# Opening of the non-channel stages: where the first weight halves are stored, when the second half-norm runs, and when its inverse root is computed

A Trainium2 kernel in Tile, reviewed for correctness before it was run.

## The reference

~~~python
import jax, jax.numpy as jnp
from jax import lax
import numpy as np
D_MODEL = 1024
BATCH = 1
SEQ = 512
DEPTH = 2
N_MIXERS = 2
FOURIER_GROUPS = 4
FOURIER_GROUP_DIM = D_MODEL // FOURIER_GROUPS
RET_HEADS = 4
RET_QK_DIM = D_MODEL // RET_HEADS
RET_V_DIM = 2 * RET_QK_DIM
RET_CHUNK = 128
ROPE_BASE = 10000.0
D_FF = -(-8 * D_MODEL // (3 * 256)) * 256
EPS = 1e-6
kernel_name = "hybrid_fourier_retention_adaln_encoder"
def rmsnorm(x, g):
    xf = x.astype(jnp.float32)
    y = xf * lax.rsqrt(jnp.mean(xf * xf, axis=-1, keepdims=True) + EPS)
    return (y * g.astype(jnp.float32)).astype(x.dtype)
def modulate(h, shift, scale):
    return h * (1.0 + scale[:, None, :]) + shift[:, None, :]
def fourier_mixer(h, w_o):
    B, S, D = h.shape
    hg = h.astype(jnp.float32).reshape(B, S, FOURIER_GROUPS, FOURIER_GROUP_DIM)
    f = jnp.fft.fftn(hg, axes=(1, 3), norm="ortho").real.astype(h.dtype)
    return f.reshape(B, S, D) @ w_o
def rotary(x, pos):
    half = x.shape[-1] // 2
    inv_freq = ROPE_BASE ** (-jnp.arange(half, dtype=jnp.float32) / half)
    ang = pos[:, None] * inv_freq[None, :]
    cos, sin = jnp.cos(ang), jnp.sin(ang)
    x1, x2 = x[..., :half], x[..., half:]
    return jnp.concatenate([x1 * cos - x2 * sin, x1 * sin + x2 * cos], axis=-1)
def chunk_retention(q, k, v, log_gamma, inclusive):
    B, H, S, dk = q.shape
    dv = v.shape[-1]
    C = RET_CHUNK
    N = S // C
    to_chunks = lambda a: jnp.moveaxis(a.reshape(B, H, N, C, a.shape[-1]), 2, 0)
    qc, kc, vc = to_chunks(q), to_chunks(k), to_chunks(v)
    t = jnp.arange(C)
    diff = t[:, None] - t[None, :]
    mask = (diff >= 0) if inclusive else (diff > 0)
    lg = log_gamma.astype(jnp.float32)[:, None, None]
    dmask = jnp.where(mask, jnp.exp(jnp.where(mask, diff, 0).astype(jnp.float32) * lg), 0.0)
    tf = t.astype(jnp.float32)[None, :, None]
    q_decay = jnp.exp((tf + 1.0) * lg)
    k_decay = jnp.exp((C - 1.0 - tf) * lg)
    chunk_decay = jnp.exp(C * lg)
    def step(R, xs):
        qb, kb, vb = xs
        scores = jnp.einsum('bhtd,bhsd->bhts', qb, kb) * dmask
        inner = jnp.einsum('bhts,bhsv->bhtv', scores, vb)
        cross = jnp.einsum('bhtd,bhdv->bhtv', qb, R) * q_decay
        R = R * chunk_decay + jnp.einsum('bhsd,bhsv->bhdv', kb * k_decay, vb)
        return R, inner + cross
    R0 = jnp.zeros((B, H, dk, dv), jnp.float32)
    _, out = lax.scan(step, R0, (qc, kc, vc))
    return jnp.moveaxis(out, 0, 2).reshape(B, H, S, dv)
def retention_mixer(h, w_in, w_out, log_g_fwd, log_g_bwd):
    B, S, _ = h.shape
    H, dk, dv = RET_HEADS, RET_QK_DIM, RET_V_DIM
    proj = h @ w_in
    q, k, v, g = jnp.split(proj, [H * dk, 2 * H * dk, 2 * H * dk + H * dv], axis=-1)
    heads = lambda a, d: a.astype(jnp.float32).reshape(B, S, H, d).transpose(0, 2, 1, 3)
    pos = jnp.arange(S, dtype=jnp.float32)
    q = rotary(heads(q, dk), pos)
    k = rotary(heads(k, dk), pos) * (dk ** -0.5)
    v = heads(v, dv)
    y_fwd = chunk_retention(q, k, v, log_g_fwd, True)
    flip = lambda a: jnp.flip(a, axis=2)
    y_bwd = flip(chunk_retention(flip(q), flip(k), flip(v), log_g_bwd, False))
    y = y_fwd + y_bwd
    mu = jnp.mean(y, axis=-1, keepdims=True)
    var = jnp.mean(jnp.square(y - mu), axis=-1, keepdims=True)
    y = (y - mu) * lax.rsqrt(var + EPS)
    y = y.transpose(0, 2, 1, 3).reshape(B, S, H * dv).astype(h.dtype)
    return (jax.nn.silu(g) * y) @ w_out
def swiglu(h, w_in, w_out):
    gate, up = jnp.split(h @ w_in, 2, axis=-1)
    return (jax.nn.silu(gate) * up) @ w_out
def setup_inputs(seed: int = 0) -> dict:
    key = jax.random.key(seed)
    ks = jax.random.split(key, 14)
    D, F = D_MODEL, D_FF
    n_four = len(range(0, DEPTH, N_MIXERS))
    n_ret = len(range(1, DEPTH, N_MIXERS))
    ret_in_w = 2 * RET_HEADS * RET_QK_DIM + 2 * RET_HEADS * RET_V_DIM
    ret_v_w = RET_HEADS * RET_V_DIM
    nrm = lambda k, shape, s: jax.random.normal(k, shape, jnp.float32) * s
    return {
        "x": nrm(ks[0], (BATCH, SEQ, D), 1.0),
        "c": nrm(ks[1], (BATCH, D), 1.0),
        "w_ada": nrm(ks[2], (DEPTH, D, 6 * D), 0.5 * D ** -0.5),
        "b_ada": nrm(ks[3], (DEPTH, 6 * D), 0.01),
        "norm_mix_g": 1.0 + nrm(ks[4], (DEPTH, D), 0.02),
        "norm_ffn_g": 1.0 + nrm(ks[5], (DEPTH, D), 0.02),
        "w_fourier_out": nrm(ks[6], (n_four, D, D), D ** -0.5),
        "w_ret_in": nrm(ks[7], (n_ret, D, ret_in_w), D ** -0.5),
        "w_ret_out": nrm(ks[8], (n_ret, ret_v_w, D), ret_v_w ** -0.5),
        "w_ffn_in": nrm(ks[9], (DEPTH, D, 2 * F), D ** -0.5),
        "w_ffn_out": nrm(ks[10], (DEPTH, F, D), F ** -0.5),
        "final_norm_g": 1.0 + nrm(ks[11], (D,), 0.02),
        "w_ada_final": nrm(ks[12], (D, 2 * D), 0.5 * D ** -0.5),
        "b_ada_final": nrm(ks[13], (2 * D,), 0.01),
    }
def reference(x, c, w_ada, b_ada, norm_mix_g, norm_ffn_g, w_fourier_out, w_ret_in, w_ret_out,
              w_ffn_in, w_ffn_out, final_norm_g, w_ada_final, b_ada_final):
    hidx = jnp.arange(RET_HEADS, dtype=jnp.float32)
    log_g_fwd = jnp.log1p(-jnp.exp2(-5.0 - hidx))
    log_g_bwd = jnp.flip(log_g_fwd)
    c_act = jax.nn.silu(c)
    for i in range(DEPTH):
        mod = c_act @ w_ada[i] + b_ada[i]
        sh1, sc1, g1, sh2, sc2, g2 = jnp.split(mod, 6, axis=-1)
        h = modulate(rmsnorm(x, norm_mix_g[i]), sh1, sc1)
        j = i // N_MIXERS
        if i % N_MIXERS == 0:
            m = fourier_mixer(h, w_fourier_out[j])
        else:
            m = retention_mixer(h, w_ret_in[j], w_ret_out[j], log_g_fwd, log_g_bwd)
        x = x + g1[:, None, :] * m
        h = modulate(rmsnorm(x, norm_ffn_g[i]), sh2, sc2)
        x = x + g2[:, None, :] * swiglu(h, w_ffn_in[i], w_ffn_out[i])
    shf, scf = jnp.split(c_act @ w_ada_final + b_ada_final, 2, axis=-1)
    return modulate(rmsnorm(x, final_norm_g), shf, scf)
_drawn_inputs = setup_inputs
def setup_inputs(seed=0):
    import zlib
    import numpy as np
    out = dict(_drawn_inputs(seed))
    spreads = {}
    factors = {'b_ada': 3.445,
     'norm_mix_g': 6.683,
     'norm_ffn_g': 6.915,
     'final_norm_g': 2.977,
     'b_ada_final': 4.284}
    for name, (base, spread) in spreads.items():
        noise = np.random.default_rng([zlib.crc32(name.encode()), seed]).standard_normal(out[name].shape)
        drawn = base * np.exp(spread * noise) if base else spread * noise
        out[name] = __import__('jax').numpy.asarray(drawn.astype(out[name].dtype))
    for name, factor in factors.items():
        out[name] = (out[name] * factor).astype(out[name].dtype)
    return out
~~~

## The kernel before

This version passed the check below.

Parts that the change does not touch are left out, as marked.

~~~python
import math
import numpy as np
import concourse.bass as bass
import concourse.tile as tile
from concourse import mybir
from concourse._compat import with_exitstack
from concourse.masks import make_identity
F32 = mybir.dt.float32
F32R = mybir.dt.float32r
I32 = mybir.dt.int32
AF = mybir.ActivationFunctionType
ALU = mybir.AluOpType
P = 128
D = 1024
S = 512
DEPTH = 2
H = 4
DK = 256
DV = 512
FF = 2816
EPS = 1e-6
NT = S // P
ND = D // P
UNITS = FF // 256
SCALES = [(0, 1), (0, 4), (1, 1), (1, 4), (2, 1)]
VECTORS = SCALES + [(i, ch) for i in range(DEPTH) for ch in (0, 2, 3, 5)] + [(2, 0)]
FFN_SUPER = [(0, 3), (3, 2), (5, 2), (7, 2), (9, 2)]
FFN_AFTER = {3: [0], 5: [1], 7: [2], 10: [3, 4]}
MASK_W = 896
LOOK = 4
LOADS = 4
SUMS = 2
URGENT = 500
# ... lines 34 to 63 left out
def _packed(inputs):
# ... lines 65 to 69 left out
    for name, (w, layer, k0, nk, c0, nc) in _plan().items():
        src = inputs[w] if layer is None else inputs[w][layer]
        if k0 is None:
            b = src[:, c0 : c0 + nc].T
        else:
            b = src[k0 * P : (k0 + nk) * P, c0 : c0 + nc].reshape(nk, P, nc).transpose(1, 0, 2)
        lst = parts.setdefault(w, [])
# ... lines 77 to 79 left out
def _tables():
    t = np.arange(S // 2)
    ang = 2 * np.pi * ((t[:, None] * np.arange(S // 2 + 1)[None, :]) % S) / S
    cos = np.cos(ang)
    cos[0, 1::2] = 0
    seq = np.concatenate([cos, np.zeros((S // 2, 1)), np.sin(ang)[:, : S // 2]], axis=1)
    g = D // 4
    d = np.arange(g)
    ang = 2 * np.pi * ((d[:, None] * d[None, :]) % g) / g
    scale = 1.0 / math.sqrt(S * g)
    cos = np.cos(ang) * scale
# ... lines 91 to 93 left out
    inv = f32(10000.0) ** (-np.arange(half, dtype=f32) / f32(half))
    a = (np.arange(S, dtype=f32)[None, :] * inv.astype(f32)[:, None]).astype(np.float64)
    rot = np.concatenate([np.cos(a), np.sin(a)], axis=1)
    lgf = np.log1p(-np.exp2(-5.0 - np.arange(H)))
    lgb = lgf[::-1]
    diff = np.arange(MASK_W)[None, :] - (S - P) - np.arange(P)[:, None]
    mask = [
        np.where(diff >= 0, np.exp(np.maximum(diff, 0) * lgf[h]), np.exp(np.maximum(-diff, 0) * lgb[h])) * DK**-0.5
# ... lines 102 to 111 left out
class InOrder:
# ... lines 113 to 116 left out
    def __exit__(self, *_):
        order = mybir.DependencyInfo(mybir.DependencyClass.NoSync, mybir.DependencyReason.DATA)
        for i in self.tc.nc.cur_bb.bb.instructions[self.known :]:
            if i.engine in self.before:
                last = self.before[i.engine]
                if last is not None:
                    self.tc.add_manual_dep(i, last, order, reason="in order")
                self.before[i.engine] = i.name
@with_exitstack
def trunk(ctx, tc, A, where, out):
    nc = tc.nc
    pool = lambda name, bufs, **kw: ctx.enter_context(tc.tile_pool(name=name, bufs=bufs, **kw))
    const = pool("const", 1)
    xpool = pool("x", 1)
    hpool = pool("h", 1)
    raws = pool("raw", 8)
    comb = pool("comb", 1)
    highs = pool("high", 5)
    lows = pool("low", 5)
    big = pool("big", 8)
    tmp = pool("tmp", 8)
    small = pool("small", 2)
    psum = pool("psum", 8, space=bass.MemoryType.PSUM)
    RS = -8192.0
    def ps():
        return psum.tile([P, 512], F32, name="ps")
    def t2k():
        return tmp.tile([P, 512], F32, name="t2k")
    def t4k(dtype=F32):
        return big.tile([P, D], dtype, name="t4k")
    def held(tag, dtype=F32R):
        return hpool.tile([P, D], dtype, name=tag)
# ... lines 149 to 166 left out
    def rsqrt_steps(columns, ys):
        ys += [small.tile([P, 1], F32, name=f"rs_y{n}") for n in range(len(columns))]
        us = [small.tile([P, 1], F32, name=f"rs_u{n}") for n in range(len(columns))]
        every = list(zip(columns, ys, us))
        for m, y, u in every:
            nc.vector.tensor_scalar(
# ... lines 173 to 187 left out
        assert s == RS
    def rsqrt_of(columns):
        ys = []
        for _ in rsqrt_steps(columns, ys):
            pass
        return ys
    def guarded(v, scale):
        m = small.tile([P, 1], F32, name="rs_m")
        nc.vector.tensor_scalar(out=m, in0=v, scalar1=scale, scalar2=EPS, op0=ALU.mult, op1=ALU.add)
        return m
    c_act = const.tile([P, D], F32, name="c_act")
    vectors = const.tile([P, 20 * ND], F32, name="vectors")
    c_cols, gains, bias = vectors[:, 0:ND], vectors[:, ND : 6 * ND], vectors[:, 6 * ND :]
    scratch = pool("scratch", 1, space=bass.MemoryType.DRAM)
    def spot(n, dtype=F32):
        return xpool.tile([P, D], dtype, name=f"x{n}")
    x = [spot(n) for n in range(4)]
    def xt(j):
        return x[j // 2][:, half(j % 2)]
    ident = const.tile([P, P], F32, name="ident")
    warm = small.tile([P, 1], F32, name="warm")
    nc.vector.memset(warm, 0.0)
    nc.scalar.activation(out=warm, in_=warm, func=AF.Silu)
    make_identity(nc, ident)
    one = const.tile([1, S // 2], F32R, name="one")
    program = []
    def add(fn, *needs):
        program.append((needs, fn))
    steps, at, fresh = [], {}, []
    state = {"step": 0, "load": 0, "piece": 0}
    loads, ready, mods, opening, wide = {}, {}, {}, set(), set()
    closing, shares = [], {(0, 1): 2, (0, 0): 2, (0, 3): 4, (0, 4): 4}
    def pieces_of(step):
        if step[0] == "ada" or len(step) != 5:
            return [step]
        kind, i, u, tag, _ = step
        if (kind, i, u) in opening:
            ks = {"1": [(0, 0)], "2": [(1, 0)], "7": [(0, 1), (1, 1)]}
        else:
            ks = {"1": [(0, 0)], "2": [(1, 0), (0, 1)], "6": [(1, 1)]}
        return [(kind, i, u, k, s) for k, s in ks.get(tag, [])]
    def issue(upto):
        while state["load"] < min(upto, len(fresh)):
            name = fresh[state["load"]]
            w, n = where[name]
            if name[:3] in wide and name[4] == 1:
                t = t4k()
            elif name[:3] == ("ada", 0, 1) and name[3] >= 4:
                t = highs.tile([P, D], F32, name="high")
            elif name[:3] == ("ada", 0, 0) and name[3] < 4:
                t = lows.tile([P, D], F32, name="low")
            else:
                t = raws.tile([P, D], F32, name="raw")
            state["last"] = nc.sync.dma_start(out=t, in_=A[w][n])
            loads[name] = t
            state["load"] += 1
    def high_low(raw):
        h = highs.tile([P, D], F32R, name="high")
        low = lows.tile([P, D], F32R, name="low")
        split(h, low, raw)
        return h, low
    def use_next():
        step = steps[state["step"]]
        state["step"] += 1
        state["piece"] += len(pieces_of(step))
        issue(state["piece"] + LOADS)
        if step[0] == "ada":
            conditioning(step, loads.pop(step))
        elif len(step) == 5:
            ready[step] = combined(step)
        else:
            h, low = (k2(t) for t in high_low(loads.pop(step)))
            ready[step] = [(h[:, k, :], low[:, k, :]) for k in range(2)]
    def combined(step):
        kind, i, u, tag, _ = step
        r = lambda k, s: loads[kind, i, u, k, s]
        def minus(dst, p, q, eng=nc.vector):
            eng.tensor_tensor(out=dst, in0=p, in1=q, op=ALU.subtract)
        if tag == "1":
            o = high_low(r(0, 0))
        elif tag == "2":
            o = high_low(r(1, 0))
            if (kind, i, u) not in opening:
                minus(r(0, 0), r(0, 1), r(0, 0))
        elif tag == "7":
            if (kind, i, u) in opening:
                minus(r(0, 0), r(0, 1), r(0, 0))
                minus(r(0, 1), r(1, 1), r(0, 1))
            o = high_low(loads.pop((kind, i, u, 0, 1)))
        elif tag == "6":
            t2 = comb.tile([P, D], F32, name="t2")
            minus(t2, r(1, 1), r(0, 0))
            minus(r(1, 0), r(1, 0), t2)
            o = high_low(t2)
            if (kind, i, u) not in opening:
                minus(r(0, 1), r(1, 1), r(0, 1))
        else:
            o = high_low(loads.pop((kind, i, u, *{"5": (0, 0), "3": (1, 1), "4": (1, 0)}[tag])))
        return k4(o[0]), k4(o[1])
    def settle(key, q=ND - 1):
        if key not in shares:
            q = ND - 1
        last = at["ada", *key, q]
        while state["step"] <= last:
            use_next()
        for name, it in closing:
            if name[:2] == key and name[2] <= q:
                for _ in it:
                    pass
    def run():
        for needs, fn in program:
            if needs:
                upto = max(at[n] for n in needs) + 1 + LOOK
                while state["step"] < min(upto, len(steps)):
                    use_next()
            fn(*[ready.pop(n) for n in needs])
    def conditioning(step, t):
        _, i, ch, q = step
        n = i * 6 + ch
        if q == 0:
            mods[i, ch] = const.tile([P, ND], F32, name=f"mod{n}")
        v = mods[i, ch]
        nc.vector.scalar_tensor_tensor(
            out=t, in0=t, scalar=1.0, in1=c_act, op0=ALU.mult, op1=ALU.mult, accum_out=v[:, q : q + 1]
        )
        for _, it in closing:
            next(it, None)
        size = shares.get((i, ch), ND)
        if (q + 1) % size == 0:
            closing.append(((i, ch, q), closed(i, ch, q + 1 - size, q)))
    def closed(i, ch, first, q):
        v = mods[i, ch][:, first : q + 1]
        cols = lambda n: slice(n * ND + first, n * ND + q + 1)
        nc.vector.tensor_tensor(out=v, in0=v, in1=bias[:, cols(VECTORS.index((i, ch)))], op=ALU.add)
        yield
        if (i, ch) in SCALES:
            nc.vector.tensor_tensor(out=v, in0=v, in1=gains[:, cols(SCALES.index((i, ch)))], op=ALU.mult)
    def part(t):
        return slice(t * 256, (t + 1) * 256)
    class Norm:
        def __init__(self, i, sc, sh):
            self.key = (i, sc), (i, sh)
            self.turned, self.mean, self.r = {}, {}, {}
            self.start()
        def sums(self, t, j):
            for c in range(2):
                if j in (0, 4, 7):
                    self.turned[t, c] = ps()
                o = self.turned[t, c]
                nc.tensor.transpose(o[:, tok(j % 4)], xt(j)[:, part(t)][:, tok(c)], ident)
                if j not in (3, 6, 7):
                    continue
                cols = slice(0 if j < 7 else 384, 512 if j != 6 else 384)
                ss = small.tile([P, 1], F32, name=f"ss{c}{j}")
                with tc.high_priority(offset=URGENT):
                    nc.scalar.activation(out=o[:, cols], in_=o[:, cols], func=AF.Square, accum_out=ss)
                    if j == 3:
                        nc.vector.tensor_scalar(out=ss, in0=ss, scalar1=1.0 / D, scalar2=EPS, op0=ALU.mult, op1=ALU.add)
                    else:
                        nc.vector.scalar_tensor_tensor(
                            out=ss, in0=ss, scalar=1.0 / D, in1=self.mean[t, c], op0=ALU.mult, op1=ALU.add
                        )
                self.mean[t, c] = ss
        def rate(self, t):
            o = ps()
            self.r[t] = o[:, 0:256]
            with tc.high_priority(offset=URGENT):
                rs = rsqrt_of([self.mean[t, c] for c in range(2)])
            for c, r in enumerate(rs):
                nc.tensor.transpose(o[:, tok(c)], r.broadcast_to([P, P]), ident)
        def spread(self, t, k):
            for key in self.key:
                settle(key, 4 * k + 3)
            with tc.high_priority(offset=URGENT):
                for _ in self.half(t, k):
                    pass
        def scale(self, t):
            self.rate(t)
            for key in self.key:
                settle(key)
            with tc.high_priority(offset=URGENT), InOrder(tc, mybir.EngineType.Activation):
                first, second = (self.half(t, k) for k in range(2))
                next(first)
                for _ in first:
                    next(second)
                for _ in second:
                    pass
        def modulated(self, t, j, dst, high=None):
            sc, sh = (mods[k][:, j : j + 1] for k in self.key)
            nc.vector.scalar_tensor_tensor(
                out=dst, in0=xt(j)[:, part(t)], scalar=sc, in1=self.r[t], op0=ALU.mult, op1=ALU.mult
            )
            if high is not None:
                nc.scalar.activation(out=high, in_=dst, func=AF.Identity, bias=sh)
            nc.scalar.activation(out=dst, in_=dst, func=AF.Identity, bias=sh)
    class Quarters(Norm):
        TAGS = {"1": 0, "2": 1, "6": 2, "3": 3, "7": 4, "5": 5, "4": 6}
        def start(self):
            self.h, self.l, self.q = {}, {}, {}
        def half(self, t, k):
            q = t4k()
            halves = [half(n) for n in range(2)]
            def held_of(tag):
                n = self.TAGS[tag]
                h, low = held(f"a{n}"), held(f"a{n + 7}")
                self.h[tag], self.l[tag] = k4(h), k4(low)
                return h, low
            def parts(tag, src):
                split(*held_of(tag), src)
            def combine(dst, p, q, op):
                nc.vector.tensor_tensor(out=dst, in0=p, in1=q, op=op)
            self.q[t, k] = q
            h = None
            if t == 0:
                h, low = held_of("12"[k])
            for j in range(4):
                self.modulated(t, 4 * k + j, q[:, part(j)], h and h[:, part(j)])
                if k and j % 2:
                    yield
            if t == 0:
                for c in halves:
                    combine(low[:, c], q[:, c], f32(h[:, c]), ALU.subtract)
            elif k == 0:
                yield
                a11 = self.q[0, 0]
                h, low = held_of("7")
                for c in halves:
                    combine(a11[:, c], a11[:, c], q[:, c], ALU.subtract)
                    nc.scalar.copy(out=h[:, c], in_=a11[:, c])
                    yield
                for c in halves:
                    combine(low[:, c], a11[:, c], f32(h[:, c]), ALU.subtract)
            else:
                a11, a12, a21 = (self.q.pop(n) for n in ((0, 0), (0, 1), (1, 0)))
                h, low = held_of("6")
                for c in halves:
                    combine(a11[:, c], q[:, c], a11[:, c], ALU.subtract)
                    split(h[:, c], low[:, c], a11[:, c])
                combine(a21, a21, q, ALU.add)
                parts("5", a21)
# ... lines 428 to 433 left out
    class Final(Norm):
        def start(self):
            pass
        def half(self, t, k):
            for j in range(4 * k, 4 * k + 4, 2):
# ... lines 439 to 442 left out
                yield
    def add_gated(key, j, sl, o):
        nc.vector.scalar_tensor_tensor(
            out=xt(j)[:, sl], in0=o, scalar=mods[key][:, j : j + 1], in1=xt(j)[:, sl], op0=ALU.mult, op1=ALU.add
        )
    def out_product(a, names, key, tail, ns=range(2)):
        last = 2 * len(names[0]) - 1
        for n in ns:
            banks = []
            for i, name in enumerate(names[n]):
                def act(w, n=n, i=i, banks=banks):
                    if i == 0:
                        banks += [ps() for _ in range(4)]
                    if 2 * i + 1 == last:
                        settle(key)
                    for j in range(4):
                        for k, b in enumerate(w):
                            kt = 2 * i + k
                            mm3(banks[j], [t[:, tok(j)] for t in b], a(kt), kt == 0, kt == last)
                        if 2 * i + 1 == last:
                            add_gated(key, 4 * n + j, slice(0, S), banks[j])
                add(act, name)
                if tail:
                    tail.pop(0)()
    def out_product_last(a, names, key, following, ns=range(2)):
        w, squared = {}, []
        def act(t, n, *pieces):
            if t == 0:
                w[n] = [b for piece in pieces for b in piece]
                if n == ns[0]:
                    settle(key)
                    made["norm"] = following()
            nxt = made["norm"]
            if ns[0] == n:
                squared.extend((t, j) for j in range(4 * n))
            for c in range(4):
                j = 4 * n + c
                o = ps()[:, 0:256]
                for k, b in enumerate(w[n]):
                    first, last = k == 0, k == len(w[n]) - 1
                    b, m = [p[:, tok(c)] for p in b], [p[:, part(t)] for p in a(k)]
                    mm3(o, b, m, first, last)
                with tc.high_priority(offset=URGENT):
                    add_gated(key, j, part(t), o)
                squared.append((t, j))
                while len(squared) > SUMS:
                    nxt.sums(*squared.pop(0))
                if (t, j) == (1, 3 if ns[0] == 0 else 6):
                    nxt.rate(0)
                    nxt.spread(0, 0)
                    if ns[0] == 0:
                        nxt.spread(0, 1)
        for t in range(2):
            for n in ns:
                add(lambda *p, t=t, n=n: act(t, n, *p), *(names[n] if t == 0 else ()))
    def last_sums():
        for j in range(ND - SUMS, ND):
            made["norm"].sums(1, j)
    made = {}
    def fourier():
        hs = S // 2
        f = []
        def front():
            tab, xin, cs = [], {}, []
            nc.sync.dma_start(out=vectors, in_=A["vectors"])
            for n in range(2):
                o = ps()
                for j in range(4):
                    nc.tensor.transpose(o[:, tok(j)], c_cols[:, 4 * n + j : 4 * n + j + 1].broadcast_to([P, P]), ident)
                cs.append(o)
            ch = []
            for p in range(2):
                for m in (p, p + 2):
                    xin[m] = t4k()
                    nc.sync.dma_start(out=xin[m], in_=A["x"][tok(m), :])
                t = held(f"a{12 + p}", F32)
                nc.sync.dma_start(out=t[:, 0 : S + 2], in_=A["t_seq"][:, p * (S + 2) : (p + 1) * (S + 2)])
                tab.append(t[:, 0 : S + 2])
                ch.append(t[:, D - 3 * P :])
            issue(8)
            for p in range(2):
                nc.sync.dma_start(out=ch[p], in_=A["t_ch"][:, 3 * p * P : 3 * (p + 1) * P])
            issue(12)
            banks = {}
            def turn(m):
                for k in range(2):
                    o = ps()
                    for j in range(4):
                        nc.tensor.transpose(o[:, tok(j)], xin[m][:, tok(4 * k + j)], ident)
                    for i in range(2):
# ... lines 533 to 535 left out
                        elif m == 2:
                            nc.scalar.copy(out=dst[:, :, hs : hs + 1], in_=src[:, :, 0:1])
                            nc.scalar.copy(out=dst[:, :, S - P + 1 : S], in_=src[:, :, P - 1 : 0 : -1])
                        else:
                            nc.scalar.copy(out=dst[:, :, hs + 1 : hs + 1 + P], in_=src[:, :, ::-1])
            tabs, means, e, o, eh, el, oh, ol = ([] for _ in range(8))
            halves = [half(n) for n in range(2)]
            for p in range(2):
                th, tl = (held(f"a{2 * p + n}")[:, 0 : S + 2] for n in range(2))
                tabs.append((th, tl))
                for n, v in enumerate((eh, el, oh, ol)):
                    v.append(held(f"a{4 + 4 * p + n}"))
                e.append(t4k())
                o.append(t4k())
            def table_low(p):
                nc.vector.tensor_tensor(out=tabs[p][1], in0=tab[p], in1=f32(tabs[p][0]), op=ALU.subtract)
            def squares(p):
                means.append([])
                for m, junk in ((p, el[p]), (p + 2, ol[p])):
                    ss = small.tile([P, 1], F32, name=f"ss{m}")
                    nc.scalar.activation(out=junk, in_=xin[m], func=AF.Square, accum_out=ss)
                    means[p].append(ss)
            def fold(p, c):
                nc.vector.scalar_tensor_tensor(
                    out=e[p][:, c], in0=xin[p][:, c], scalar=rs[0], in1=o[p][:, c], op0=ALU.mult, op1=ALU.add
                )
                nc.scalar.copy(out=eh[p][:, c], in_=e[p][:, c])
                yield
                nc.vector.scalar_tensor_tensor(
                    out=o[p][:, c], in0=xin[p][:, c], scalar=rs[0], in1=o[p][:, c], op0=ALU.mult, op1=ALU.subtract
                )
                nc.scalar.copy(out=oh[p][:, c], in_=o[p][:, c])
                yield
            def scaled(p):
                for c in halves:
                    if p:
                        nc.scalar.mul(out=o[p][:, c], in_=xin[p + 2][:, c], mul=rs[1])
                    else:
                        nc.vector.tensor_scalar(
                            out=o[p][:, c], in0=xin[p + 2][:, c], scalar1=rs[1], scalar2=None, op0=ALU.mult
                        )
            def lows_of(p):
                for c in halves:
                    nc.vector.tensor_tensor(out=el[p][:, c], in0=e[p][:, c], in1=f32(eh[p][:, c]), op=ALU.subtract)
                    nc.vector.tensor_tensor(out=ol[p][:, c], in0=o[p][:, c], in1=f32(oh[p][:, c]), op=ALU.subtract)
                    yield
            with InOrder(tc, mybir.EngineType.Activation):
                for n in range(2):
                    nc.scalar.activation(out=one[:, n::2], in_=ident[0:1, :], func=AF.Copy, scale=0.0, bias=float(n))
                nc.vector.tensor_scalar(out=gains, in0=gains, scalar1=1.0 / RS, scalar2=None, op0=ALU.mult)
                scales = bias[:, 0 : len(SCALES) * ND]
                nc.vector.tensor_scalar(out=scales, in0=scales, scalar1=1.0, scalar2=None, op0=ALU.add)
                squares(0)
                for n, c in enumerate(cs):
                    nc.scalar.activation(out=c_act[:, half(n)], in_=c, func=AF.Silu)
                rs = rsqrt_of([guarded(m, 1.0 / D) for m in means[0]])
                squares(1)
                nc.scalar.copy(out=tabs[0][0], in_=tab[0])
# ... lines 594 to 599 left out
                for todo in (fold(0, halves[1]), lows_of(0), range(3)):
                    for _ in todo:
                        next(parts, None)
                rs = more
                nc.scalar.copy(out=tabs[1][0], in_=tab[1])
                scaled(1)
# ... lines 606 to 613 left out
            ]
            for p, (even, odd, tabs) in enumerate(pairs):
                for d in range(ND):
                    if p == 0:
                        banks[d] = ps()
                    for t, c, w, at in (even, odd):
                        mm3(
# ... lines 621 to 629 left out
            for g in range(4):
                settle(*((0, 1), 2 * g + 3) if g < 3 else ((0, 0), 1))
                settle((0, 1), 2 * g + 1)
                t = k2(held(f"a{g}", F32))
                for k in range(2):
                    d = 2 * g + k
                    nc.scalar.mul(out=t[:, k, :], in_=banks[d], mul=mods[0, 1][:, d : d + 1])
                a.append(t)
                if g % 2 == 0:
                    o = k2(ps())
                for k in range(2):
                    nc.tensor.matmul(o[:, g % 2, :], ch[k][:, 2 * P :], t[:, k, hs:S], start=k == 0, stop=k == 1)
# ... lines 642 to 648 left out
                turn(2 + g // 2)
            made.update(ch=ch, a=a, sines=sines)
        def halves_of(g):
            ch, a, q = made["ch"], made["a"][g], made["sines"][g]
            tiles = []
            for i in range(2):
                o = ps()
                for k in range(2):
                    nc.tensor.matmul(
                        o[:, 0 : hs + 1], ch[k][:, tok(i)], a[:, k, 0 : hs + 1], start=k == 0, stop=k == 1
                    )
                tiles.append((o, t2k(), k2(held(f"a{4 + 2 * g + i}"))))
            yield
            for (o, t, p), signs in zip(tiles, ((ALU.subtract, ALU.add), (ALU.add, ALU.subtract))):
                nc.scalar.copy(out=t[:, hs : hs + 1], in_=o[:, hs : hs + 1])
                nc.vector.tensor_tensor(out=t[:, 0:hs], in0=o[:, 0:hs], in1=q, op=signs[0])
# ... lines 665 to 669 left out
            for o, t, p in tiles:
                nc.vector.tensor_tensor(out=p[:, 1, :], in0=t, in1=f32(p[:, 0, :]), op=ALU.subtract)
                f.append((p[:, 0, :], p[:, 1, :]))
        going, order = [], InOrder(tc, mybir.EngineType.DVE)
        def lows_of_two(g):
            if g < 4:
                settle((0, 0), 2 * g)
            if g >= 2:
                with tc.high_priority(offset=URGENT):
                    next(going[g - 2], None)
        def sums_of_two(g):
            if g < 3:
                settle((0, 0), 2 * g + 2)
            if 0 < g < 5:
                with tc.high_priority(offset=URGENT):
                    next(going[g - 1])
            if g < 4:
                settle((0, 0), 2 * g + 1)
                a = made["a"][g]
                nc.vector.scalar_tensor_tensor(
                    out=a[:, :, 0], in0=mods[0, 0][:, 2 * g : 2 * g + 2], scalar=float(S), in1=a[:, :, 0],
                    op0=ALU.mult, op1=ALU.add,
                )
                going.append(halves_of(g))
                next(going[g])
        def ordered(fn, *args):
            with order:
                fn(*args)
        add(lambda: ordered(front))
# ... lines 699 to 708 left out
    class Unit:
        def __init__(self, kind, i, u, quarter, turned=False, urgent=0):
            self.key, self.quarter, self.turned, self.urgent = (kind, i, u), quarter, turned, urgent
        def p(self, tag):
            add(lambda w: self.product(tag, w), (*self.key, tag, 0))
        def ps(self, tags):
            for tag in tags:
                self.p(tag)
        def product(self, tag, w):
            norm = made["norm"]
            if tag in "127":
                self.__dict__["xwz"["127".index(tag)]] = ps()
            o = {"1": "x", "2": "w", "6": "x", "7": "z", "5": "x", "3": "x", "4": "z"}[tag]
            o = self.__dict__[o]
            each = [(j, k) for k in range(4) for j in range(2)]
            for n, m in ((0, 0), (0, 1), (1, 0)):
                for j, k in each:
                    a = norm.op(tag)[n][:, k, tok(j) if self.turned else slice(0, 256)]
                    b = w[m][:, k, slice(0, 256) if self.turned else tok(j)]
                    if not self.turned:
                        a, b = b, a
                    nc.tensor.matmul(
                        o[:, j * 256 : (j + 1) * 256], a, b, start=tag in "127" and n == m == j == k == 0,
                        stop=n == 1 and k == 3, skip_group_check=True,
                    )
            copies = {"1": "c11", "6": "c21", "5": "c22"}
            plus = {"2": "c11", "5": "c22", "4": "c21"}
            with tc.high_priority(offset=URGENT):
                if tag in copies:
                    t = t2k()
                    nc.scalar.copy(out=t, in_=o)
                    self.__dict__[copies[tag]] = t
                if tag in plus:
                    t = self.__dict__[plus[tag]]
                    nc.vector.tensor_tensor(out=t, in0=t, in1=self.z if tag == "5" else o, op=ALU.add)
            if tag in "2534":
                t, c, done = {"2": (0, 0, "c11"), "5": (1, 1, "c22"), "3": (0, 1, "x"), "4": (1, 0, "c21")}[tag]
                with tc.high_priority(offset=self.urgent):
                    self.quarter(t, c, self.__dict__[done], tag == "3")
    def first_units(u0, u1, u2, channels=False):
        for u in (u0, u1, u2):
            opening.add(u.key)
        wide.add(u1.key)
        spread = lambda t, k: add(lambda: made["norm"].spread(t, k))
        if channels:
            add(last_sums)
            u0.p("1")
            u1.p("1")
            add(lambda: made["norm"].rate(1))
            spread(1, 0)
            u2.p("1")
            spread(0, 1)
            u0.ps("72")
            spread(1, 1)
            u1.p("2")
            u2.p("2")
        else:
            u0.p("1")
            add(last_sums)
            u0.p("2")
            u1.p("1")
            add(lambda: made["norm"].scale(1))
            u1.p("2")
            u2.ps("12")
            u0.p("7")
        for u, t in ((u0, "6"), (u1, "7"), (u0, "5"), (u1, "6"), (u0, "3"), (u0, "4"), (u1, "5")):
            u.p(t)
    def swiglu(hid):
        c = {}
        def quarter(t, s, a, in_psum):
            if s == 0:
                nc.scalar.activation(out=a, in_=a, func=AF.Silu)
            c[t, s] = a
            if not c.keys() >= {(t, 0), (t, 1)}:
                return
            sg, up = c[t, 0], c[t, 1]
            if t == 0:
                c["hid"] = k2(t4k(F32R)), k2(t4k(F32R))
            h, low = c["hid"]
            sl = slice(t * 256, (t + 1) * 256)
            nc.vector.tensor_tensor(out=sg, in0=up, in1=sg, op=ALU.mult)
            split(h[:, :, sl], low[:, :, sl], k2(sg))
            if t == 1:
                hid.extend((h[:, j, :], low[:, j, :]) for j in range(2))
        return quarter
    def ffn(i, following):
        hid, tail = [], []
        units = [Unit("fi", i, u, swiglu(hid)) for u in range(UNITS)]
        def drain():
            if tail:
                tail.pop(0)()
        def out_of(s):
            u0, nu = FFN_SUPER[s]
            names = [[("fo", i, u, n) for u in range(u0, u0 + nu)] for n in range(2)]
            a = lambda k: hid[2 * u0 + k]
            if s + 1 < len(FFN_SUPER):
                out_product(a, names, (i, 5), tail)
            else:
                out_product_last(a, names, (i, 5), following)
        first_units(*units[:3], channels=i == 0)
        for n in range(1, UNITS):
            u = units[n]
# ... lines 811 to 816 left out
            elif n > 2:
# ... lines 818 to 820 left out
                drain()
                u.ps("675")
            tail.extend([lambda u=u: u.p("3"), lambda u=u: u.p("4")])
            for s in FFN_AFTER.get(n, []):
                out_of(s)
    def retention(i, following):
# ... lines 827 to 831 left out
        def keep_x():
            for n in range(4):
                r["x", n] = scratch.tile([P, D], F32, name=f"keep{n}")
                nc.sync.dma_start(out=r["x", n], in_=x[n])
        def load_rot(n):
            r["rot"] = k2(spot(n))
            with tc.issue_after(state["last"].ins):
                nc.sync.dma_start(out=r["rot"], in_=A["t_rot"].rearrange("p (k t) -> p k t", t=S))
        def load_mask(h):
            r["mask"] = spot(0)
            nc.sync.dma_start(out=r["mask"][:, 0:MASK_W], in_=A["t_mask"][:, h * MASK_W : (h + 1) * MASK_W])
        def rotary():
            new = {}
            def quarter(t, s, a, in_psum):
                if s not in new:
                    new[s] = r["qk"[s]] = k2(t4k(F32R)), k2(t4k(F32R))
                hi, lo = new[s]
# ... lines 849 to 856 left out
        def values_in():
            new = {}
            def quarter(t, s, a, in_psum):
                if t not in new:
                    new[t] = r["v", t] = k2(t4k(F32R)), k2(t4k(F32R))
                vh, vl = new[t]
# ... lines 863 to 865 left out
        def gated():
            def quarter(t, s, a, in_psum):
                sg = t2k() if in_psum else a
                nc.scalar.activation(out=sg, in_=a, func=AF.Silu)
                if "yn" in r:
                    times(t, s, sg)
                else:
                    r["early"] = t, s, sg
            return quarter
# ... lines 875 to 877 left out
        def scores(st):
            sc = ps()
            (qh, ql), (kh, kl) = r["q"], r["k"]
            for d in range(2):
# ... lines 882 to 888 left out
        def values():
            y = [ps() for _ in range(NT)]
            for st in range(NT):
                p = r.pop(("p", st))
# ... lines 893 to 900 left out
            for m in range(NT):
                st6 = small.tile([P, 6], F32, name="st6")
                mv = small.tile([P, 2], F32, name="mv")
                sc = small.tile([P, 1], F32, name="gn_scale")
                sh = small.tile([P, 1], F32, name="gn_shift")
                nc.vector.bn_stats(out=st6, in_=y[m])
                nc.vector.bn_aggr(out=mv, in_=st6)
                (rs,) = rsqrt_of([guarded(mv[:, 1:2], 1.0)])
                nc.vector.tensor_scalar(out=sc, in0=rs, scalar1=1.0 / RS, scalar2=None, op0=ALU.mult)
                nc.vector.scalar_tensor_tensor(out=sh, in0=mv[:, 0:1], scalar=-1.0, in1=sc, op0=ALU.mult, op1=ALU.mult)
                nc.scalar.activation(
# ... lines 912 to 915 left out
        def turn(m, h):
            o = ps()
            for k in range(4):
                nc.tensor.transpose(o[:, tok(k)], r["yn"][m // 2][:, m % 2, tok(k)], ident)
            if h < H - 1:
                if m == 0:
                    r["z", h] = scratch.tile([P, 4, S], F32, name=f"z{h}")
# ... lines 923 to 1056 left out
def kernel(**inputs):
# ... lines 1058 to 1072 left out
    for name, a in arrays.items():
        a = np.ascontiguousarray(a)
        feeds[f"in_{name}"] = a
        A[name] = nc.dram_tensor(f"in_{name}", a.shape, mybir.dt.from_np(a.dtype), kind="ExternalInput").ap()
    out = nc.dram_tensor("out_y", (D, S), F32, kind="ExternalOutput").ap()
# ... lines 1078 to 1082 left out
~~~

## The change

While the second token half of a norm is being scaled, the tensor engine should have more products to run. The high and low parts of the first four weight combinations now go into operand slots of the norm (`a2` to `a5`, `a9` to `a12`) that stay empty until `scale(1)` fills them. The `high` and `low` pools are thereby free for later combinations, and the second product of `u1` moves ahead of `scale(1)`. The reciprocal-root steps are split from `rate` and start right after the last sums.

~~~diff
--- before.py
+++ after.py
@@ -214,9 +214,9 @@
     def add(fn, *needs):
         program.append((needs, fn))
     steps, at, fresh = [], {}, []
     state = {"step": 0, "load": 0, "piece": 0}
-    loads, ready, mods, opening, wide = {}, {}, {}, set(), set()
+    loads, ready, mods, opening, wide, homes = {}, {}, {}, set(), set(), {}
     closing, shares = [], {(0, 1): 2, (0, 0): 2, (0, 3): 4, (0, 4): 4}
     def pieces_of(step):
         if step[0] == "ada" or len(step) != 5:
             return [step]
@@ -240,11 +240,14 @@
                 t = raws.tile([P, D], F32, name="raw")
             state["last"] = nc.sync.dma_start(out=t, in_=A[w][n])
             loads[name] = t
             state["load"] += 1
-    def high_low(raw):
-        h = highs.tile([P, D], F32R, name="high")
-        low = lows.tile([P, D], F32R, name="low")
+    def high_low(raw, step=None):
+        if step in homes:
+            h, low = (held(f"a{n}") for n in homes[step])
+        else:
+            h = highs.tile([P, D], F32R, name="high")
+            low = lows.tile([P, D], F32R, name="low")
         split(h, low, raw)
         return h, low
     def use_next():
         step = steps[state["step"]]
@@ -263,11 +266,11 @@
         r = lambda k, s: loads[kind, i, u, k, s]
         def minus(dst, p, q, eng=nc.vector):
             eng.tensor_tensor(out=dst, in0=p, in1=q, op=ALU.subtract)
         if tag == "1":
-            o = high_low(r(0, 0))
+            o = high_low(r(0, 0), step)
         elif tag == "2":
-            o = high_low(r(1, 0))
+            o = high_low(r(1, 0), step)
             if (kind, i, u) not in opening:
                 minus(r(0, 0), r(0, 1), r(0, 0))
         elif tag == "7":
             if (kind, i, u) in opening:
@@ -326,9 +329,9 @@
         return slice(t * 256, (t + 1) * 256)
     class Norm:
         def __init__(self, i, sc, sh):
             self.key = (i, sc), (i, sh)
-            self.turned, self.mean, self.r = {}, {}, {}
+            self.turned, self.mean, self.r, self.rs = {}, {}, {}, {}
             self.start()
         def sums(self, t, j):
             for c in range(2):
                 if j in (0, 4, 7):
@@ -347,14 +350,17 @@
                         nc.vector.scalar_tensor_tensor(
                             out=ss, in0=ss, scalar=1.0 / D, in1=self.mean[t, c], op0=ALU.mult, op1=ALU.add
                         )
                 self.mean[t, c] = ss
+        def steps(self, t):
+            with tc.high_priority(offset=URGENT):
+                self.rs[t] = rsqrt_of([self.mean[t, c] for c in range(2)])
         def rate(self, t):
+            if t not in self.rs:
+                self.steps(t)
             o = ps()
             self.r[t] = o[:, 0:256]
-            with tc.high_priority(offset=URGENT):
-                rs = rsqrt_of([self.mean[t, c] for c in range(2)])
-            for c, r in enumerate(rs):
+            for c, r in enumerate(self.rs[t]):
                 nc.tensor.transpose(o[:, tok(c)], r.broadcast_to([P, P]), ident)
         def spread(self, t, k):
             for key in self.key:
                 settle(key, 4 * k + 3)
@@ -497,8 +503,9 @@
                 add(lambda *p, t=t, n=n: act(t, n, *p), *(names[n] if t == 0 else ()))
     def last_sums():
         for j in range(ND - SUMS, ND):
             made["norm"].sums(1, j)
+        made["norm"].steps(1)
     made = {}
     def fourier():
         hs = S // 2
         f = []
@@ -748,8 +755,11 @@
     def first_units(u0, u1, u2, channels=False):
         for u in (u0, u1, u2):
             opening.add(u.key)
         wide.add(u1.key)
+        if not channels:
+            order = [(u, t) for u in (u0, u1) for t in "12"]
+            homes.update({(*u.key, t, 0): h for (u, t), h in zip(order, [(4, 11), (2, 9), (5, 12), (3, 10)])})
         spread = lambda t, k: add(lambda: made["norm"].spread(t, k))
         if channels:
             add(last_sums)
             u0.p("1")
@@ -765,11 +775,10 @@
         else:
             u0.p("1")
             add(last_sums)
             u0.p("2")
-            u1.p("1")
+            u1.ps("12")
             add(lambda: made["norm"].scale(1))
-            u1.p("2")
             u2.ps("12")
             u0.p("7")
         for u, t in ((u0, "6"), (u1, "7"), (u0, "5"), (u1, "6"), (u0, "3"), (u0, "4"), (u1, "5")):
             u.p(t)
~~~

## The check

The check is the build for the chip, then a run in the instruction-level simulator with its race detector on. The run must end, and the outputs must be finite and agree with the reference within bounds. The ways it can end:

A. it passes
B. a data race: two accesses to the same memory (SBUF, PSUM or DRAM) that nothing orders, a PSUM bank conflict among them
C. a semaphore race: a wait that different increments can meet, or an increment or clear that is not ordered with a wait and can change what the wait sees
D. deadlock or hang: instructions wait on each other for ever, whether the build finds the cycle, the simulator stops, or the run times out
E. NaN or inf turns up in an output or on the way
F. wrong values: finite, but they differ from the reference by more than the check allows
G. a read of memory that was never written or still holds another tile's data, or an access out of bounds
H. the build refuses the kernel: no space, an operand or instruction that the hardware rules do not allow, or a check of the builder such as low-precision accumulation
I. the chip stops the program with an error

## The review, before the run

**Homes in `hpool` (one slot per tag).** The keys `(*u.key, t, 0)` match the step tuples. The four pairs are the slots of operands "7", "6", "5" and "3", which `scale(1)` writes. Their weight readers, `u0` "1", `u0` "2", `u1` "1" and `u1` "2", are all emitted before `scale(1)`. At the end of `ffn(0)`, the look-ahead reaches `u0` "1" only at the items of `out_product_last`. By then the tail products "3" and "4" of unit 10 have been emitted. Any older reader only delays the new tile. Shapes and dtype equal those of `high` and `low`. Safe.

**`steps` and `rate`.** `mean[1, c]` is complete after j = 7. `rs_y` has two buffers, and no other `rsqrt_of` runs between `steps(1)` and `rate(1)`. `rate(0)` still computes its own. Safe.

**PSUM.** The order is `u0.x`, two banks for the sums, `u0.w`, `u1.x`, `u1.w`, then the rate bank. Each `w` bank is freed by the add into `c11`. Eight banks suffice.

**`high`, `low`, `raw`.** The step order is unchanged because `scale` has no needs. `high` and `low` carry less than before. In `raw`, `u0` holds four pieces, `u1` two and `u2` two, which makes eight. Safe.

**`big` (tag `t4k`, 8 slots).** This deserves the least trust. Tiles of one tag are first written in code order, so moving `u1.p("2")` also moves the tiles that its quarter allocates.

In `ffn(1)` the quarter of "2" only runs Silu in place; `hid` comes at "3". That stage is fine.

In retention, `gated` keeps a single `r["early"]`, so the gate should be `u2`, which gets only "1" and "2" in the opening. That leaves the q/k and value units as `u0` and `u1`. Both `rotary` and `values_in` allocate two `t4k` tiles at their first quarter, which is tag "2".

The wide loads of `u1` (s = 1) also use `t4k`. With no conditioning steps in between, `LOOK` = 4 uses step `u2` "1" at item `u0` "1". `issue(state["piece"] + LOADS)` then reaches the ninth piece, W1 = `u1` (0,1). W2 follows at item `u0` "2".

- Before: q(0,0), q(0,1), W1, W2, two of `u0`, q(1,0), q(1,1). That is exactly 8. The two tiles of `u1` came after `scale` had freed the q tiles.
- After: q(0,0), q(0,1), W1, W2, two of `u0`, two of `u1`. That is already 8 before q(1,0) is first written.

What can be freed without `scale(1)`?
- q(0,0) and q(0,1) are popped in `half(1, 1)`, after q(1,1) is written.
- The q/k and value tiles wait for the rest of their units, which need operands "7", "6" and so on.
- W1 can go: its last reader is the split of `u1` "7", which takes the fifth `high` slot.
- W2 is read until `u1` "3". Its `high` tile queues behind `u0` "7" and `u0` "6", whose products need `scale(1)`.

So 7 tiles stay, q(1,0) takes the eighth slot, and q(1,1) has none. `half(1, 1)` cannot run, so q(0,0) and q(0,1) are never released. The cycle closes and the scheduler should report it at build.

If the rotary table sits in a slot of `x` and `u1` is the q/k unit, the move closes a second cycle. The quarter would need the table, the table would need `x` released by `scale`, and q(1,0) would have to follow the quarter.

The way out is in lines not shown. Conditioning steps interleaved in the opening could push the wide loads behind `scale`, leaving 8 tiles. The exact fit of 8 in the old order argues against that.

**Races and numerics.** The framework derives ordering from the tiles, and the arithmetic is unchanged.

Chances: A 0.22, B 0.01, C 0.01, D 0.68, E 0.01, F 0.02, G 0.02, H 0.02, I 0.01.

Forecast: D

## The result

The version deadlocked.

~~~text
DeadlockException: Deadlock detected!
Tile high_5246 (needed by I-5248, InstTensorCopy from kernel.py::160) is waiting for a slot of tag 'high' (without tag= or offset=, a tile's tag is its name) of pool 'high' (bufs=5); all of that tag's slots are held by high_5021, high_5055, high_5152, high_5183, high_5217.
Tile raw_5146 (needed by I-5147, InstDMACopy from kernel.py::241) is waiting for a slot of tag 'raw' (without tag= or offset=, a tile's tag is its name) of pool 'raw' (bufs=8); all of that tag's slots are held by raw_4469, raw_4503, raw_4509, raw_4543, raw_4549, raw_4623, raw_5015, raw_5017.
Tile t4k_5111 (needed by I-5112, InstTensorScalarPtr from kernel.py::383) is waiting for a slot of tag 't4k' (without tag= or offset=, a tile's tag is its name) of pool 'big' (bufs=8); all of that tag's slots are held by t4k_4802, t4k_4819, t4k_4979, t4k_5011, t4k_5012, t4k_5085, t4k_5086, t4k_5098.
If the tiles on a line above must be live at the same time, raise bufs= for their tag or give some of them another tag.
  line 1087, in kernel: with tile.TileContext(nc) as tc:
~~~

## The repair

A later version passed the same check. Against the failing version:

~~~diff
--- before.py
+++ after.py
@@ -751,40 +751,42 @@
             if tag in "2534":
                 t, c, done = {"2": (0, 0, "c11"), "5": (1, 1, "c22"), "3": (0, 1, "x"), "4": (1, 0, "c21")}[tag]
                 with tc.high_priority(offset=self.urgent):
                     self.quarter(t, c, self.__dict__[done], tag == "3")
     def first_units(u0, u1, u2, channels=False):
         for u in (u0, u1, u2):
             opening.add(u.key)
         wide.add(u1.key)
         if not channels:
-            order = [(u, t) for u in (u0, u1) for t in "12"]
+            order = [(u0, "1"), (u0, "2"), (u1, "1"), (u2, "1")]
             homes.update({(*u.key, t, 0): h for (u, t), h in zip(order, [(4, 11), (2, 9), (5, 12), (3, 10)])})
         spread = lambda t, k: add(lambda: made["norm"].spread(t, k))
         if channels:
             add(last_sums)
             u0.p("1")
             u1.p("1")
             add(lambda: made["norm"].rate(1))
             spread(1, 0)
             u2.p("1")
             spread(0, 1)
             u0.ps("72")
             spread(1, 1)
             u1.p("2")
             u2.p("2")
         else:
             u0.p("1")
             add(last_sums)
             u0.p("2")
-            u1.ps("12")
+            u1.p("1")
+            u2.p("1")
             add(lambda: made["norm"].scale(1))
-            u2.ps("12")
+            u1.p("2")
+            u2.p("2")
             u0.p("7")
         for u, t in ((u0, "6"), (u1, "7"), (u0, "5"), (u1, "6"), (u0, "3"), (u0, "4"), (u1, "5")):
             u.p(t)
     def swiglu(hid):
         c = {}
         def quarter(t, s, a, in_psum):
             if s == 0:
                 nc.scalar.activation(out=a, in_=a, func=AF.Silu)
             c[t, s] = a
~~~

## Which parts matter

Each of these was run through the same check:

- only the part of the repair at lines 760 to 760 (from `order = [(u, t) for u in (u0, u1) for t in "12"]`) of the failing version: deadlocked ("DeadlockException: Deadlock detected! / Tile raw_5146 (needed by I-5147, InstDMACopy from kernel.py::241) is waiting for a slot of tag 'raw' (without tag= or offset=, a tile's tag is its name) of pool 'raw' (bufs=8); all of that tag's slots are held by raw_4469, raw_4503, raw_4509, raw_4543, raw_4549, raw_4623, raw_5015, raw_5017. / Tile high_5246 (needed by I-5248, InstTensorCopy from kernel.py::160) is waiting for a slot of tag 'high' (without tag= or offset=, a tile's tag is its name) of pool 'high' (bufs=5); all of that tag's slots are held by high_5")
- only the part of the repair at lines 779 to 781 (from `u1.ps("12")`) of the failing version: passed the check

## Why

The fault is `u1.ps("12")` placed ahead of `add(lambda: made["norm"].scale(1))`. It moves the second product of `u1`, and the tiles its quarter takes from pool `big`, in front of the two tiles that `scale(1)` needs. The tag `t4k` has eight slots, and tiles of one tag are first written in code order.

The numbers in the message can be counted, taking one counter for tiles and instructions. That reading fits `t4k_5111` with `I-5112`, and `raw_5146` with `I-5147`.

- In `half` for t = 0, k = 0 come the tile, two held tiles, four calls of `modulated` at three instructions each, and two subtractions. That is 17, the step from `t4k_4802` to `t4k_4819`. These are q(0,0) and q(0,1).
- In `scale(1)`, q(1,0) is followed by eight instructions of `modulated`, two held tiles, one subtraction and one copy. Then `next(second)` allocates q(1,1). From `t4k_5098` this arrives at `t4k_5111`. By the hunk offsets, line 383 is the write in `modulated`.
- `t4k_5011`, `t4k_5012` and `t4k_5085`, `t4k_5086` are adjacent pairs, as `rotary` and `values_in` allocate them for `u0` and `u1`. Which unit has which role is in lines left out.
- `t4k_4979` fits the second wide load, piece (1,1) of `u1`. The first is gone, because the split of `u1` "7" has run.

So the holders in code order are q(0,0), q(0,1), the wide load, the pair of `u0`, the pair of `u1` and q(1,0): eight. The waiter q(1,1) comes after all of them, and none can leave before it:

- q(0,0), q(0,1) and q(1,0) are popped only in the last branch of `half(1, 1)`, after q(1,1) is written.
- The pairs wait for products that need operands of `scale(1)`. Even operand "7" is incomplete: its second `nc.scalar.copy` follows the activations on q(1,1) under `InOrder`.
- The wide load is read until the split of `u1` "3".

The other two waiters follow from this. With the step order taken from the program and `LOOK` = 4, the five `high` holders are the weights of `u0` "7", `u0` "6", `u1` "7", `u0` "5" and `u1` "6". Their products come after `scale(1)` and need its operands. `high_5246` is then `u0` "3", and `raw_5146` waits for a piece which that split would release. The split of `u1` "3" queues still further back.

In the repair, the lines `u1.p("1")`, `u2.p("1")`, `scale(1)`, `u1.p("2")`, `u2.p("2")` remove the fault; alone they passed. The pair of `u1` is again first written after q(1,1). Ahead of that stand two q tiles, two wide loads at most, the pair of `u0` and two q tiles, which is eight. This is a cure, since the demand now fits the slots. `u2` "1" can stand before `scale(1)` because tag "1" only copies into `t2k`.

The changed `order = ...` line is not needed to remove the deadlock; alone it still deadlocked. It gives the home slots to the four products that now precede `scale(1)`. The split of `steps` from `rate` stays in both passing versions.

The runs do not separate moving `u1` "2" back from moving `u2` "1" forward. Moving only `u1.p("2")` back with the homes kept is not run, nor is a larger `bufs` for `big`.

## On a chip

The build stops, so no program from this version would reach a chip. The cycle comes from the code and its slot counts rather than from a strict checker: the Trainium skill's page on debugging hangs names an unsatisfiable set of dependencies as a cause of kernel hangs, though nothing shown ran this order on a chip.

## The review in hindsight

The forecast was right, and for the right reason. The deciding step was to ask what the quarter of `u1.p("2")` allocates, and then to count pool `big` before and after the move. The line "So 7 tiles stay, q(1,0) takes the eighth slot, and q(1,1) has none" is what the message reports, with W1 released and W2 held.

Two smaller points do not hold up as well. The possible second cycle through the rotary table is not borne out: `t4k_5085`, `t4k_5086` and `t4k_5098` all hold slots, so their first writes were placed.

The `raw` line, "which makes eight. Safe", counts only the pieces that the opening itself places in `raw`. The step for `u0` "7" also issues two further pieces, which fit `raw_5015` and `raw_5017`. That tag appears in the message, but only as a consequence, since the passing part gives `raw` no more slots and takes no load from it; by the program's order it merely swaps two of its loads.

## What to carry to other kernels

When a product or stage is moved earlier, list the tiles that its epilogue allocates, not only its operands, and recount each tag in the new code order. For a full tag, ask of every holder whether it can be released without the tile that comes next; a ring of holders that all need the waiter is a deadlock. A schedule that fills a pool exactly has no room for one more early tile. When several tags are reported, trace which wait feeds the others: here a reordering alone cleared waits on three tags.
